# A change to a kernel

A Trainium2 kernel in raw Bass. Each change is traced through the code before it is run; then its result is given, and at the end why.

## The inputs

From the reference program:

~~~python
D_MODEL = 1024
BATCH = 1
SEQ = 512
DEPTH = 1
HEAD_DIM = D_MODEL // 16
RET_HEADS = 8
NSA_HEADS = 8
NSA_KV_GROUPS = 2
HEADS_PER_GROUP = NSA_HEADS // NSA_KV_GROUPS
RET_WIDTH = RET_HEADS * HEAD_DIM
NSA_WIDTH = NSA_HEADS * HEAD_DIM
MIX_WIDTH = RET_WIDTH + NSA_WIDTH
KV_WIDTH = NSA_KV_GROUPS * HEAD_DIM
RET_CHUNK = 128
RET_ROPE_BASE = 10000.0
NSA_ROPE_BASE = 500000.0
ROPE_DIM = HEAD_DIM // 4
CMP_BLOCK = 32
CMP_STRIDE = 16
CMP_HIDDEN = 256
SLC_BLOCK = 64
SLC_TOPK = 16
WINDOW = 512
NSA_QBLK = 64
NEG = -1e30
BIG = 1e9
EPS = 1e-6
SPLITS = (RET_WIDTH, RET_WIDTH, RET_WIDTH, RET_WIDTH, NSA_WIDTH, 6 * KV_WIDTH, 3 * NSA_HEADS, NSA_WIDTH)
PROJ_WIDTH = sum(SPLITS)
MLA_HEADS = 8
QK_NOPE = 64
QK_ROPE = 32
QK_HEAD = QK_NOPE + QK_ROPE
V_HEAD = 64
Q_LORA = 256
KV_LORA = 128
ROPE_THETA = 10000.0
Q_BLOCK = 128
RWKV_HEADS = 8
RWKV_HEAD = 64
RWKV_DIM = RWKV_HEADS * RWKV_HEAD
DECAY_LORA = 64
AAA_LORA = 64
GATE_LORA = 128
GN_EPS = 64e-5
PEER_HEADS = 8
TOPK = 16
def setup_inputs(seed=0):
    out = dict(first_inputs(seed))
    for name, value in second_inputs(seed + 1).items():
        if name != "x":
            out[name + "_2"] = value
    return out
def setup_inputs(seed=0):
    import zlib
    import numpy as np
    out = dict(_drawn_inputs(seed))
    spreads = {}
    factors = {'g_post': 3.475,
     'cmp_pe_k': 8.0,
     'cmp_w1_k': 3.345,
     'cmp_w2_k': 3.394,
     'cmp_pe_v': 8.0,
     'norm_mix_2': 5.172,
     'q_a_norm_2': 64.0,
     'w_uq_2': 19.383,
     'kv_a_norm_2': 64.0,
     'q_norm_2': 64.0,
     'k_norm_2': 64.0,
     'w_decay_up_2': 64.0,
     'w_aaa_up_2': 3.54,
     'aaa_base_2': 5.076,
     'k_k_2': 64.0,
     'k_a_2': 7.406,
     'r_k_2': 4.053,
     'ln_x_w_2': 64.0,
     'ln_x_b_2': 200.0,
     'norm_ffn_2': 37.6,
     'w_ukv_2': 4.844,
     'w_o_mla_2': 4.837,
     'decay_base_2': 8.0,
     'w_query_2': 8.0,
     'sub_keys1_2': 8.0,
     'sub_keys2_2': 8.0,
     'expert_down_2': 8.0,
     'expert_up_2': 8.0}
    for name, (base, spread) in spreads.items():
        noise = np.random.default_rng([zlib.crc32(name.encode()), seed]).standard_normal(out[name].shape)
        drawn = base * np.exp(spread * noise) if base else spread * noise
        out[name] = __import__('jax').numpy.asarray(drawn.astype(out[name].dtype))
    for name, factor in factors.items():
        out[name] = (out[name] * factor).astype(out[name].dtype)
    return out
~~~

## The kernel

This version passes the check below. Parts that the changes do not touch are left out, as marked.

~~~python
from contextlib import ExitStack
from dataclasses import dataclass
import numpy as np
import concourse.bass as bass
from concourse import mybir
F32 = mybir.dt.float32
F32R = mybir.dt.float32r
BF16 = mybir.dt.bfloat16
I32 = mybir.dt.int32
U32 = mybir.dt.uint32
ALU = mybir.AluOpType
ACT = mybir.ActivationFunctionType
AXX = mybir.AxisListType.X
ADD, SUB, MUL, MAX, MIN, EQ, POW = (ALU.add, ALU.subtract, ALU.mult, ALU.max, ALU.min, ALU.is_equal, ALU.pow)
P = 128
NT = 4
D = 1024
NJ = 8
H = 8
# ... lines 20 to 24 left out
NE_ = 24
# ... lines 26 to 76 left out
    def then_inc(self, sem, n):
        return self
# ... lines 79 to 84 left out
    def up(self, *key):
        self.n += self.step
        self.values[key] = self.n
        return self.sem, self.step
# ... lines 89 to 92 left out
    def now(self):
        return (self, self.n)
    def end(self):
        return (self, None)
# ... lines 97 to 100 left out
    def wait_ge(self, *values):
        for v in values:
            if v is None:
                continue
            s, n = v
            n = s.total if n is None else n
            if self.e is not None and self.seen.get(id(s), 0) < n:
                self.seen[id(s)] = n
                self.e.wait_ge(s.sem, n)
    def mark(self, name):
        self.marks[name] = [s.now() for s in self.sigs]
    def at(self, name):
        return self.marks.get(name, ()) if Eng.counting else self.marks[name]
# ... lines 114 to 124 left out
    def take(self, *key, at=None):
        if self.order is not None:
            prev = self.before.get(key)
        else:
            if at is None:
                at = self.turns[self.n] if self.turns else self.n % len(self.views)
                self.n += 1
            assert key not in self.used, key
            self.used.add(key)
            self.of[key] = at
            prev = self.held.get(at)
            self.held[at] = key
        if prev is None:
            return ()
        return self.back.get(prev, ()) if Eng.counting else self.back[prev]
    def __call__(self, *key):
        return self.views[self.of.get(key, 0) if Eng.counting else self.of[key]]
    def give(self, key, *values):
        self.back[key] = values
class Space:
    def __init__(self, ap, base, size):
        self.ap, self.at, self.end = ap, base, base + size
    def get(self, *shape):
        n = int(np.prod(shape))
        assert self.at + n <= self.end, (self.at, n, self.end)
        v = self.ap[:, self.at:self.at + n]
        self.at += n
        if len(shape) == 1:
            return v
        names = "abcd"[:len(shape)]
        return v.rearrange(f"p ({' '.join(names)}) -> p {' '.join(names)}",
                           **{names[k]: shape[k] for k in range(len(shape))})
# ... lines 157 to 160 left out
def tt(E, out_, a, b, op):
    return E.e.tensor_tensor(out_, a, b, op) if E.e else SKIP
def ts(E, out_, a, s1, s2, op0, op1=None):
    if not E.e:
        return SKIP
    return E.e.tensor_scalar(out_, a, s1, s2, op0, op1) if op1 is not None else E.e.tensor_scalar(out_, a, s1, None, op0)
def stt(E, out_, a, s, b, op0, op1):
    return E.e.scalar_tensor_tensor(out=out_, in0=a, scalar=s, in1=b, op0=op0, op1=op1) if E.e else SKIP
def red(E, out_, a, op, negate=None):
    return E.e.tensor_reduce(out_, a, AXX, op, negate=negate) if E.e else SKIP
def act(E, out_, a, f, **kw):
    return E.e.activation(out_, a, f, **kw) if E.e else SKIP
def cps(E, out_, a):
    return E.e.activation(out_, a, ACT.Copy) if E.e else SKIP
def cp(E, out_, a):
    return E.e.tensor_copy(out_, a) if E.e else SKIP
# ... lines 177 to 181 left out
    return E.e.matmul(out_, l, r, start=start, stop=stop) if E.e else SKIP
def dma(E, out_, in_):
    return E.e.dma_start(out_, in_) if E.e else SKIP
# ... lines 185 to 191 left out
    for _ in range(n):
        next(stream, None)
def drain(stream):
    for _ in stream:
        pass
def tr(E, out_, in_, ident):
    n = in_.shape[0]
    return E.e.transpose(out_, in_, ident[0:n, 0:n]) if E.e else SKIP
# ... lines 200 to 205 left out
def build(nc, A, out):
# ... lines 207 to 209 left out
    with ctx:
        T, V, S, G, Q = [Eng() for _ in range(5)]
# ... lines 212 to 216 left out
        def arrival(name):
            return Sig(ctx.enter_context(nc.semaphore(name)), 16)
# ... lines 219 to 228 left out
        nlow = 19816
        nph = alln - nlow
        hT_at, wslot_at, hi_at = 728, 7528, alln - 3 * 4096
        a_at, m_at = nlow + 8192, nlow + 16384
# ... lines 233 to 237 left out
        def rview(at, *shape):
            return Space(rpiece[at][:, :], 0, int(np.prod(shape))).get(*shape)
        root = Space(low[:, :], 0, nlow)
        cst = root.get(NCST)
        C = {}
# ... lines 243 to 246 left out
        ident = C["ident"]
# ... lines 248 to 250 left out
        hT = root.get(NJ, 512)
        gt1_2 = root.get(D)
        gt2_2 = root.get(D)
        colm = root.get(64)
# ... lines 255 to 261 left out
        whole = phase.rest()
        assert root.at == nlow
        hTl = rview(hT_at, NJ, 512)
        wlo = [rview(wslot_at + 4096 * i, 4096) for i in range(NW)]
        hTh = rview(hi_at, NJ, 512)
        whi = [rview(hi_at + 4096 * (i + 1), 4096) for i in range(2)]
        banks = [ctx.enter_context(nc.psum_tensor(f"ps{i}", [P, 512], F32))[:, :] for i in range(8)]
        ps, po = Slots(banks[0:6]), Slots(banks[6:8])
# ... lines 270 to 286 left out
        pem, dvem = steps(T, "pe_mod"), steps(V, "dve_mod")
        ct, cch = phase.get(32), phase.get(8)
        end = Space(high[:, :], nph - 1248, 1248)
        gcols = end.get(24 + 8 + 48 + 8 + 8)
        b1c, gp1, b2c, gp2, gp3 = (gcols[:, 0:24], gcols[:, 24:32], gcols[:, 32:80], gcols[:, 80:88], gcols[:, 88:96])
        posi = phase.get(16)
        pos = phase.get(16)
        G1 = phase.get(D)
# ... lines 295 to 304 left out
        MOD = [("col", "w_ada", w, 0, half, 8 * w) for w in range(2) for half in range(2)]
# ... lines 306 to 319 left out
        def q_mod(m):
            _, src, w, _, half, _ = MOD[m]
# ... lines 322 to 361 left out
        def v_mod_close(m):
            kind, _, _, _, half, to = MOD[m]
# ... lines 364 to 372 left out
        def v_finish_cols(base, bcol, bat, gp, dve, key):
            sh, sc = colm[:, base:base + 8], colm[:, base + 8:base + 16]
            V.wait_ge(dvem.now(), d_cols.end())
            tt(V, sh, sh, bcol[:, bat:bat + 8], ADD).then_inc(*dve.up("sh", key))
            tt(V, sc, sc, bcol[:, bat + 8:bat + 16], ADD).then_inc(*dve.up("sc", key))
            V.wait_ge(dve("sc", key))
            stt(V, sc, sc, 1.0, gp, ADD, MUL).then_inc(*dve.up("cols", key))
        def s_norm(t, x, xh, ss, sa, sg, *ready):
            S.wait_ge(*ready)
            act(S, xh[:, t, :], x[:, t, :], ACT.Square, accum_out=ss[:, t:t + 1]).then_inc(*sa.up("sq", t))
            if t % 2 == 0:
                S.wait_ge(sg("rms", t), sa("sq", t))
                act(S, xh[:, t, :], x[:, t, :], ACT.Copy, scale=ss[:, 4 + t:5 + t]).then_inc(*sa.up("xh", t))
        def v_norm(t, x, xh, ss, sa, sv, sg):
            r = ss[:, 4 + t:5 + t]
            V.wait_ge(sa("sq", t))
            ts(V, r, ss[:, t:t + 1], 1.0 / D, 1e-6, MUL, ADD).then_inc(*sv.up("ms", t))
            if t % 2:
                V.wait_ge(sg("rms", t))
                ts(V, xh[:, t, :], x[:, t, :], r, None, MUL).then_inc(*sv.up("xh", t))
        def g_norm(t, ss, sv, sg):
# ... lines 394 to 399 stand in the diff
                T.wait_ge(*ps.take("hT", st, j))
                b = ps("hT", st, j)
                for t in range(NT):
                    i = tr(T, b[:, t * P:(t + 1) * P], xh[:, t, j * P:(j + 1) * P], ident)
                i.then_inc(*sp.up("hT", j))
# ... lines 405 to 419 stand in the diff
                             (b2c, "b_ada_2_c"), (gp2, "norm_mix_2"), (gp3, "norm_ffn_2")):
                dma(Q, dst, A[src]).then_inc(*d_cols.up())
# ... lines 422 to 425 left out
        def act_start():
            S.wait_ge(d_cols.end())
            act(S, ct[:, 16:32], ct[:, 0:16], ACT.Tanh, scale=0.5).then_inc(*act0.up("tanh"))
# ... lines 429 to 435 left out
                cps(S, hT[:, j, :], ps("hT", 0, j)).then_inc(*act0.up("raw", j))
# ... lines 437 to 536 left out
        pe1, dve1, act1, pool1 = four("mix1")
        d_c1, d_cw = arrival("c1"), arrival("cmpw")
        ph = phase.rest()
# ... lines 540 to 548 left out
        mix = ph.get(NT, D)
# ... lines 550 to 567 left out
        st = ph.get(64)
# ... lines 569 to 578 left out
        def tok(t):
            return slice(t * P, (t + 1) * P)
# ... lines 581 to 621 left out
        def g_rope_part(sg, tm, key, x, n, half, cosa, sina, *ready, parts=P):
            u = tm(*key)[0:parts, 0:n * 4 * half].rearrange("p (a n h) -> p a n h", a=4, n=n)
            c_, s_ = bx(cosa, 1, (parts, n, half)), bx(sina, 1, (parts, n, half))
            x1, x2 = x[:, :, 0:half], x[:, :, half:2 * half]
# ... lines 626 to 674 left out
        def pe_ret(t):
            for e in range(2):
                T.wait_ge(act1("turn", "rq", t), act1("turn", "rk", t), *ps.take("rs", t, e))
                rows, b = slice(64 * e, 64 * e + 64), ps("rs", t, e)
# ... lines 679 to 766 left out
        def s_kv(t):
# ... lines 768 to 771 left out
            for kind in range(3):
                src = a[:, kind * 128:(kind + 1) * 128].rearrange("p (g d) -> p g d", g=2)
# ... lines 774 to 777 left out
            src = b[:, 0:128].rearrange("p (g d) -> p g d", g=2)
# ... lines 779 to 902 left out
        pe2, dve2, act2, pool2 = four("nsa")
        d_g1b, d_xt, d_xs1 = arrival("g1b"), arrival("xt"), arrival("xs1")
# ... lines 905 to 917 left out
        sm = a1.get(2, 64)
        att = a1.get(2, 512)
        au = a1.get(2, 512)
        G1b = kc2[0].rearrange("p a b -> p (a b)")[:, 0:D]
        xt = a1.get(NT, D)
# ... lines 923 to 949 left out
        def v_compress(late):
            V.wait_ge(d_cw.end())
            for x in range(2):
                for g in range(2):
                    for aa in range(2):
                        src = kc2[x][:, g, 1 + 16 * aa:1 + 16 * aa + 512].rearrange(
# ... lines 956 to 990 left out
        class Attn:
# ... lines 992 to 997 left out
                b = ps("S", self.sp, i)
# ... lines 999 to 1020 left out
                red(V, it.nmx, ps("S", self.sp, i)[:, 0:n], MAX, negate=True).then_inc(*self.sv.up("max", i))
# ... lines 1022 to 1024 left out
            def s_feed(self, i):
# ... lines 1026 to 1030 left out
                act(S, self.ring[i % 3][0][:, 0:n], ps("S", self.sp, i)[:, 0:n], ACT.Exp, bias=it.nmx, scale=it.scale,
                    accum_out=it.sum).then_inc(*self.sa.up("exp", i))
                ps.give(("S", self.sp, i), self.sa.now())
            def back(self, E, i):
                it = self.items[i]
                n = (it.t + 1) * P
                sig = self.sa if E is S else self.sv
# ... lines 1038 to 1087 left out
        for t in range(NT):
            for kind in range(2):
                for h in range(H):
                    rows, g, sv_ = slice(64 * (h % 2), 64 * (h % 2) + 64), h // 4, sm[:, t % 2, :]
                    at = 16 + 24 * kind
                    nsa_items.append(Head(
                        t, h, len(nsa_items), (t, kind), nqT[rows, h // 2, tok(t)], KT[rows, kind, g, 0:(t + 1) * P],
                        lambda kb, kind=kind, g=g: vs[:, kind, kb, g * 64:g * 64 + 64],
                        sv_[:, at + h:at + h + 1], sv_[:, at + 8 + h:at + 9 + h], 1.0, tuple))
        nsa = Attn(nsa_items, ring_a, pe2, dve2, act2)
        def pe_compressed(t, stage):
            if stage == 0:
                for e in range(2):
                    T.wait_ge(dve2("kcT"), *ps.take("cs", t, e))
                    rows, b = slice(64 * e, 64 * e + 64), ps("cs", t, e)
# ... lines 1103 to 1124 left out
                    tt(V, sc8.rearrange("p (a e) n -> p e a n", e=2)[:, e], halves(ps("cs", t, e), 4, 32),
                       bx(K1["cneg"][:, t * 32:t * 32 + 32], 1, (P, 4, 32)), ADD).then_inc(*dve2.up())
# ... lines 1127 to 1151 left out
        def v_weigh(it):
            if it.h < H - 1:
                return
            t, kind = it.bank
            sv_, at = sm[:, t % 2, :], 16 + 24 * kind
            gv = gl[:, t, :].rearrange("p (h c) -> p h c", c=3)
            u, b = au[:, (2 * t + kind) % 2, :], po(pe2, t, kind)
# ... lines 1159 to 1161 left out
            stt(V, sv_[:, at + 16:at + 24], sv_[:, at + 16:at + 24], 0.25, gv[:, :, 1 + kind], MUL, MUL).then_inc(*dve2.up())
            V.wait_ge(dve2.now(), pe2("O", it.i))
            if t:
# ... lines 1165 to 1174 stand in the diff
            tt(G, att[:, t % 2, :], att[:, t % 2, :], au[:, (2 * t + kind) % 2, :], ADD).then_inc(*pool2.up("att", t, kind))
            if kind == 1:
                G.wait_ge(pool2("att", t, 1), dve1("silu", "sg2", t))
# ... lines 1178 to 1185 stand in the diff
                if it.t == 0 and at < 4:
                    compressed(0, at)
                if it.t + 1 < NT and at in (5, 7, 9, 11):
# ... lines 1189 to 1200 left out
        def pool_nsa(late):
            g_rope_part(pool2, tmps, ("kc", 0), kcs[0:64], 2, 8, trig[0:64, 4, 0, 0:8], trig[0:64, 4, 1, 0:8],
                        act2("kcs"), parts=64)
            G.wait_ge(dve2("flat", 1))
            dma(G, G1b, A["g_post"].partition_broadcast(P)).then_inc(*d_g1b.up())
            dma(G, xt, A["x"].rearrange("(t p) d -> p t d", p=P)).then_inc(*d_xt.up())
            step(late, 16)
            nsa_run(G, nothing, g_weigh, late)
# ... lines 1209 to 1271 stand in the diff
                m = ss2[:, 0, t:t + 1]
                G.wait_ge(dve3("oms", t))
                tt(G, m, m, nhalf[:, 0:1], POW).then_inc(*pool3.up("orms", t))
                g_norm(t, sm[:, 1, :], dve3, pool3)
            meet(G, "out1")
        def sp_out1():
            for n in range(2):
                q_weights(("out1", n), (jn, rows8(A["w_out"][:, n * 512:n * 512 + 512])))
        pe4, dve4, act4, pool4 = four("mla")
        d_nrm, d_psz = arrival("nrm"), arrival("psz")
        d_ps = [arrival("ps0"), arrival("ps1")]
        ph = whole.rest()
# ... lines 1284 to 1296 left out
        sq = m2.get(2, H, 96)
# ... lines 1298 to 1312 left out
                    x = mm(T, ps("ps", i)[:, 0:n], hT[:, j, tok(t)], w[:, j, :], j == 0, j == NJ - 1)
# ... lines 1314 to 1322 left out
                cps(S, pst[:, i % 2, 0:n], ps("ps", i)[:, 0:n]).then_inc(*act4.up("ps", i))
# ... lines 1324 to 1344 left out
        def attend(E, done=nothing):
# ... lines 1346 to 1441 left out
        def v_qk_norm(t):
            q_, k_ = qk[:, t % 2, 0], qk[:, t % 2, 1]
            ms = mst[:, t, 8:32]
# ... lines 1445 to 1483 left out
        def pool_mla():
# ... lines 1485 to 1495 left out
            for t in range(NT):
                q_, k_ = qk[:, t % 2, 0], qk[:, t % 2, 1]
                ms = mst[:, t, 8:32]
# ... lines 1499 to 1641 left out
            mm(T, ps("up", t, 0), loT[0:64, 0], wup[0:64, 0:512], True, True).then_inc(*pe5.up())
            mm(T, ps("up", t, 1), loT[64:128, 0], wup[64:128, 0:512], True, True).then_inc(*pe5.up())
            mm(T, ps("up", t, 2), loT[:, 1], wup[:, 512:1024], True, True).then_inc(*pe5.up("up", t))
        def v_up(t):
            V.wait_ge(pe5("up", t), d_row.end())
            tt(V, L, ps("up", t, 0), dbase, ADD).then_inc(*dve5.up())
            ps.give(("up", t, 0), dve5.now())
            tt(V, a_, ps("up", t, 1), abase, ADD).then_inc(*dve5.up("up", t))
# ... lines 1650 to 1654 left out
            cps(S, gs[t % 2], ps("up", t, 2)).then_inc(*act5.up("g", t))
# ... lines 1656 to 1808 left out
                    i = mm(T, ps("sa", t, c)[rw, tok(p)], WT[:, c, p], Tc[:, p], True, True)
# ... lines 1810 to 1817 left out
                    b = ps("st", t, c)
# ... lines 1819 to 1836 left out
                tt(V, SA[rw, :], ps("sa", t, c)[rw, :], U[rw, :], ADD).then_inc(*dve5.up("sa", t, c))
# ... lines 1838 to 1841 left out
                    tt(V, Tn, Tc, v4(ps("st", t, c)), ADD).then_inc(*dve5.up("Tn", t, c))
# ... lines 1843 to 1972 left out
        def dve_rwkv():
# ... lines 1974 to 2041 left out
                step(between, 4)
                state = dve_state(t)
# ... lines 2044 to 2055 stand in the diff
            side = first_tile(S)
            for i, _ in enumerate(attend(S)):
                step(side, FIRST_AT.count(i))
# ... lines 2059 to 2064 left out
            for t in range(NT):
# ... lines 2066 to 2098 left out
                cps(S, U, ps("u", t)).then_inc(*act5.up("u", t))
                ps.give(("u", t), act5.now())
                S.wait_ge(pe5("wt", t))
                for c in range(2):
                    cps(S, WT[:, c], v64(ps("wt", t, c))).then_inc(*act5.up("wt", t))
# ... lines 2104 to 2109 left out
                step(between, 2)
                state = act_state(t)
            step(state, 3)
# ... lines 2113 to 2119 stand in the diff
            s_block(0)
            drain(gates)
        def pool_rwkv():
# ... lines 2123 to 2187 left out
        actw, dvew, poolw = steps(S, "act_split"), steps(V, "dve_split"), steps(G, "pool_split")
        HI = Slots(whi)
        STREAM = [rows8(A[nm]) for nm in ("w_o_mla_2", "w_o_rwkv_2")]
        STREAM += [rows8(A["w_out_2"][:, n * 512:n * 512 + 512]) for n in range(2)]
        STREAM += [rows8(A["w_query_2"][:, n * 512:n * 512 + 512]) for n in range(4)]
        FIRST_DOWN = len(STREAM)
# ... lines 2194 to 2197 left out
        DOWN_AT, UP_AT = {}, {}
# ... lines 2199 to 2205 left out
        def low_of(i):
            return (G, poolw) if 5 <= i < FIRST_MAIN else (V, dvew)
        def q_block(i):
            src = STREAM[i]
# ... lines 2210 to 2216 left out
        def s_block(k):
            S.wait_ge(loaded("s", k), *HI.take("s", k))
            for x, c in enumerate(CHUNKS):
                cps(S, HI("s", k)[:, c], W("s", k)[:, c]).then_inc(*actw.up(k, x))
        def low_block(E, k):
            for x, c in enumerate(CHUNKS):
                E.wait_ge(actw(k, x))
                tt(E, wlo[W.of.get(("s", k), 0)][:, c], W("s", k)[:, c], HI("s", k)[:, c].bitcast(F32), SUB).then_inc(
                    *low_of(k)[1].up(k, x))
        def s_enter(i):
            if i + 1 < len(STREAM):
                s_block(i + 1)
# ... lines 2229 to 2237 stand in the diff
        def mm3(out_, lh, ll, rh, rl, start, stop):
            mm(T, out_, lh, rh, start, False)
            mm(T, out_, lh, rl, False, False)
            return mm(T, out_, ll, rh, False, stop)
        def up_chunk(b, wh, wl, m):
            c = slice(m * P, (m + 1) * P)
            for j in range(NJ):
                i = mm3(b, wh[:, j, c], wl[:, j, c], hTh[:, j, :], hTl[:, j, :], j == 0, j == NJ - 1)
            return i
        pe6, dve6, act6, pool6 = four("out2")
        d_gate = [arrival("gate0"), arrival("gate1")]
        d_or, d_x2, d_xs2 = arrival("or"), arrival("x2"), arrival("xs2")
        ph = Space(high[:, :], NT * 512, hi_at - nlow - NT * 512)
        xt6 = ph.get(NT, D)
# ... lines 2252 to 2260 stand in the diff
            return slice(n * 512, n * 512 + 512)
        def pe_split_into(w):
            src = omla if w == 0 else orr
            for j in range(4):
                T.wait_ge(*ps.take("oT", w, j), d_or.end() if w else None)
                for t in range(NT):
# ... lines 2267 to 2320 stand in the diff
                for n in range(2):
                    if n and not w:
                        low_enter(V, w)
                    for t in range(NT):
                        b, gate = ps("o2", w, n, t), gates_[w][:, t, half(n)]
# ... lines 2326 to 2344 stand in the diff
        def act_out2():
# ... lines 2346 to 2361 stand in the diff
        def pool_out2():
            G.wait_ge(d_y.end())
            dma(G, orr, oro.rearrange("(t p) d -> p t d", p=P)).then_inc(*d_or.up())
            for n in range(2):
                for t in range(NT):
                    G.wait_ge(dve6("o2", 1, n, t))
                    m = mix6[:, t, half(n)]
                    tt(G, m, m, gates_[1][:, t, half(n)], ADD).then_inc(*pool6.up("mix", n, t))
            G.wait_ge(dve6("o2", 0, 1, NT - 1))
# ... lines 2371 to 2381 stand in the diff
        def sp_out2(gates):
            sp_end(NT - 1)
            for E in ALL:
# ... lines 2385 to 2387 left out
            drain(gates)
            q_block(1)
            Q.wait_ge(d_gt[0].end(), d_gt[1].end())
# ... lines 2391 to 2406 stand in the diff
        sk = early.get(2, P)
        qT = early.get(16, 512)
        sb_ = early.get(2, 16, P)
# ... lines 2410 to 2418 left out
        UST = Slots(ustb, [(u, m) for u in range(NE_) for m in range(4)])
        def pe_early():
            for u in range(NE_):
                wh, wl = pe_enter(FIRST_DOWN + u, NJ)
                for m in range(4):
# ... lines 2424 to 2428 left out
                    if m < 3:
                        wh, wl = pe_enter(FIRST_DOWN + u, NJ)
        def act_early():
            for u in range(NE_):
                s_enter(FIRST_DOWN + u)
                for m in range(4):
                    S.wait_ge(pee(u, m), *UST.take(u, m))
                    act(S, UST(u, m), ps("early", u, m), ACT.Gelu_apprx_tanh).then_inc(*acte.up(u, m))
# ... lines 2437 to 2442 left out
                    yield
        def sp_early():
            for u in range(NE_):
# ... lines 2446 to 2453 stand in the diff
                T.wait_ge(act7("q", 3, 3), d_sk.end(), *ps.take("sc", t, n))
                for m in range(4):
                    i = mm(T, ps("sc", t, n)[:, m * P:(m + 1) * P], qT[:, 4 * n + m, tok(t)], sk[:, m % 2, :], True, True)
                i.then_inc(*pe7.up("sc", t, n))
        def s_scores(t):
            if t >= 2:
                S.wait_ge(dve7("i2", t - 2, "sub", 15))
            for n in range(4):
                S.wait_ge(pe7("sc", t, n))
                cps(S, sb_[:, t % 2, 4 * n:4 * n + 4, :], v4(ps("sc", t, n))).then_inc(*act7.up("sc", t, n))
                ps.give(("sc", t, n), act7.now())
        def v_top16(t, what, n, src, vals, idx, side):
# ... lines 2466 to 2468 left out
            for m in range(n):
                V.wait_ge(dve7("v1", t, what, m))
                top8_at(V, idx(m)[:, 0:8], vals(m)[:, 0:8], src(m)).then_inc(*dve7.up("i1", t, what, m))
            step(side)
            for m in range(n):
                V.wait_ge(dve7("i1", t, what, m))
                top8_off(V, src(m), vals(m)[:, 0:8], src(m), NEGF).then_inc(*dve7.up("off", t, what, m))
            step(side)
            for m in range(n):
                V.wait_ge(dve7("off", t, what, m))
                top8(V, vals(m)[:, 8:16], src(m)).then_inc(*dve7.up("v2", t, what, m))
            step(side)
            for m in range(n):
                V.wait_ge(dve7("v2", t, what, m))
                top8_at(V, idx(m)[:, 8:16], vals(m)[:, 8:16], src(m)).then_inc(*dve7.up("i2", t, what, m))
# ... lines 2484 to 2495 stand in the diff
        def pe_ids(t):
            T.wait_ge(dve7("gate", t), *ps.take("ids", t))
            for w in range(3):
                i = tr(T, ps("ids", t)[:, tok(w)], ids[:, w, :], ident)
            i.then_inc(*pe7.up("ids", t))
        def s_ids(t):
            S.wait_ge(pe7("ids", t))
            cps(S, hkT[:, :, tok(t)], ps("ids", t)[:, 0:384].rearrange("p (a b) -> p a b", a=3)).then_inc(*act7.up("ids", t))
# ... lines 2504 to 2516 left out
                cps(S, hTh[:, j, :], hT[:, j, :]).then_inc(*actw.up("hTh", j, 1))
# ... lines 2518 to 2541 left out
        def dve_top(side):
# ... lines 2543 to 2547 left out
            def rows(x):
# ... lines 2549 to 2687 left out
        UNITS = [(u,) for u in ORDER]
        GB = Slots([ls.get(NTB, 4, TB) for _ in range(2)], UNITS)
        assert ls.at == a_at - nlow
        AB = Slots([ls.get(4, 512) for _ in range(4)], UNITS)
        Al = [rview(a_at + 2048 * i, 4, 512) for i in range(4)]
        assert ls.at == m_at - nlow
        AH = Slots([rview(m_at + 2048 * i, 4, 512) for i in range(2)], UNITS)
        xo = Space(high[:, :], a_at - nlow, 4096).get(NT, D)
        def g_fetch(u):
            k = GB.of[u,]
            G.wait_ge(*GB.take(u))
            dma(G, GB(u).rearrange("p b a t -> p b (a t)"), gd_[:, :, 4 * u:4 * u + 4, :].rearrange("b p a t -> p b (a t)")).then_inc(
# ... lines 2700 to 2706 stand in the diff
            for m in range(4):
                a = AB(u)[:, m, :]
                V.wait_ge(d_a[AB.of[u,]](u) if u < NE_ else act9("gelu", u, m))
                a4 = a.rearrange("p (b t) -> p b t", b=NTB)
                tt(V, a4, a4, GB(u)[:, :, m, :], MUL).then_inc(*dve9.up("gated", u, m))
                V.wait_ge(act9("hi", u, m))
                tt(V, Al[AB.of[u,]][:, m, :], a, AH(u)[:, m, :].bitcast(F32), SUB).then_inc(*dve9.up("lo", u, m))
            GB.give((u,), dve9.now())
        def s_gates(u):
            S.wait_ge(*AH.take(u))
            for m in range(4):
                S.wait_ge(dve9("gated", u, m))
                cps(S, AH(u)[:, m, :], AB(u)[:, m, :]).then_inc(*act9.up("hi", u, m))
        def pe_compute(u):
            wh, wl = pe_enter(DOWN_AT[u], NJ)
# ... lines 2722 to 2731 left out
        def pe_sum(u):
            wh, wl = pe_enter(UP_AT[u], 4)
            T.wait_ge(dve9("lo", u, 3))
            for t in range(NT):
                for n in range(2):
                    T.wait_ge(*ps.take("y", u, t, n))
                    for m in range(4):
                        i = mm3(ps("y", u, t, n), AH(u)[:, m, tok(t)], Al[AB.of[u,]][:, m, tok(t)], wh[:, m, half(n)],
                                wl[:, m, half(n)], m == 0, m == 3)
                    i.then_inc(*pe9.up("y", u, t, n))
            pe_leave(UP_AT[u], pe9)
            AB.give((u,), pe9.now())
# ... lines 2744 to 2750 stand in the diff
                    V.wait_ge(pe9("y", u, t, n))
                    if before is None:
                        cp(V, y, ps("y", u, t, n)).then_inc(*dve9.up("y", u, t, n))
# ... lines 2754 to 2760 left out
        def late(u):
            return u is not None and u >= NE_
# ... lines 2763 to 2876 left out
        for _ in range(2):
# ... lines 2878 to 2937 left out
    A = {}
    for name, (shape, dt) in shapes.items():
        A[name] = nc.dram_tensor("in_" + name, shape, dt, kind="ExternalInput").ap()
    for name, shape in (("xs", (512, D)), ("ps", (513, RW)), ("orw", (512, 512)), ("gd", (16, P, P, 32)), ("gt", (2, P, NT, D)), ("au", (NE_, P, 2048))):
        A[name] = nc.dram_tensor("scratch_" + name, shape, F32, kind="Internal").ap()
# ... lines 2943 to 2952 left out
~~~

## The check

Each version is built for the chip and then run in the instruction-level simulator with its race detector on. The run must end, and the outputs must be finite and agree with the reference within bounds. A version can fail by a data race, a semaphore race, a deadlock, NaN or inf, wrong values, a read of memory that it has not written, or a refusal by the build. The simulator fills memory that was never written with NaN and refuses most reads of bytes that still belong to an earlier tile. The race detector takes semaphore waits and drains, with what follows from them, as order. Queue order serves between TensorE's matmuls and transposes, except in the row-tile case below; on another engine it does not order a compute instruction's write after an earlier compute instruction's read, whatever the distance. It also counts as data races, when nothing orders them, two engines on one PSUM bank and 32-partition quadrant, reads included; two matmuls from different row tiles of one tiling mode into one bank and quadrant; and two Pool instructions in which different Q7 cores both read or both write the same 16 partitions, the cores being counted from each operand's start partition. A wait on an engine's compute instruction covers its earlier compute instructions. Most reads of SBUF or PSUM bytes last written under another tensor's name are refused, padding included.

## Change 1, to the kernel above

~~~diff
--- before.py
+++ after.py
@@ -394,6 +394,36 @@
             r = ss[:, 4 + t:5 + t]
             G.wait_ge(sv("ms", t))
             tt(G, r, r, nhalf[:, 0:1], POW).then_inc(*sg.up("rms", t))
+        def s_norm_last(x, xh, ss, sa, sg, *ready):
+            t = NT - 1
+            for n in range(2):
+                h = slice(n * 512, n * 512 + 512)
+                S.wait_ge(ready[n])
+                act(S, xh[:, t, h], x[:, t, h], ACT.Square, accum_out=ss[:, 8 + n:9 + n]).then_inc(*sa.up("sq", t, n))
+            S.wait_ge(sg("rms", t), sa("sq", t, 1))
+            act(S, xh[:, t, 0:512], x[:, t, 0:512], ACT.Copy, scale=ss[:, 4 + t:5 + t]).then_inc(*sa.up("xh", t))
+        def v_norm_last(x, xh, ss, sa, sv, sg):
+            t = NT - 1
+            r = ss[:, 4 + t:5 + t]
+            V.wait_ge(sa("sq", t, 0))
+            ts(V, ss[:, 8:9], ss[:, 8:9], D * 1e-6, None, ADD).then_inc(*sv.up("ms0", t))
+            V.wait_ge(sa("sq", t, 1), sv("ms0", t))
+            ts(V, r, ss[:, 9:10], ss[:, 8:9], 1.0 / D, ADD, MUL).then_inc(*sv.up("ms", t))
+            V.wait_ge(sg("rms", t))
+            ts(V, xh[:, t, 512:1024], x[:, t, 512:1024], r, None, MUL).then_inc(*sv.up("xh", t))
+        def row_bank(st, j):
+            return po if st and j in (0, NJ - 1) else ps
+        def pe_rows(name, st, src, sp, ready):
+            for t in range(NT):
+                for j in range(NJ):
+                    T.wait_ge(*ready(t, j // 4))
+                    if t == 0:
+                        T.wait_ge(*row_bank(st, j).take(name, st, j))
+                    i = tr(T, row_bank(st, j)(name, st, j)[:, tok(t)], src[:, t, j * P:(j + 1) * P], ident)
+                    if t == NT - 1:
+                        i.then_inc(*sp.up(name, j))
+        def normed(sa, sv):
+            return lambda t, n: [(sv if (n if t == NT - 1 else t % 2) else sa)("xh", t)]
         def pe_hT(xh, st, sp, sa, sv):
             T.wait_ge(*[(sv if t % 2 else sa)("xh", t) for t in range(NT)], d_cst.end())
             for j in range(NJ):
@@ -405,15 +435,15 @@
         def s_hT(st, base, sp, sa, cols):
             for j in range(1, NJ, 2):
                 S.wait_ge(sp("hT", j), cols)
-                act(S, hT[:, j, :], ps("hT", st, j), ACT.Identity, scale=colm[:, base + 8 + j:base + 9 + j],
+                act(S, hT[:, j, :], row_bank(st, j)("hT", st, j), ACT.Identity, scale=colm[:, base + 8 + j:base + 9 + j],
                     bias=colm[:, base + j:base + j + 1]).then_inc(*sa.up("hT", j))
-                ps.give(("hT", st, j), sa.now())
+                row_bank(st, j).give(("hT", st, j), sa.now())
         def v_hT(st, base, sp, sv, cols):
             for j in range(0, NJ, 2):
                 V.wait_ge(sp("hT", j), cols)
-                ts(V, hT[:, j, :], ps("hT", st, j), colm[:, base + 8 + j:base + 9 + j], colm[:, base + j:base + j + 1],
+                ts(V, hT[:, j, :], row_bank(st, j)("hT", st, j), colm[:, base + 8 + j:base + 9 + j], colm[:, base + j:base + j + 1],
                    MUL, ADD).then_inc(*sv.up("hT", j))
-                ps.give(("hT", st, j), sv.now())
+                row_bank(st, j).give(("hT", st, j), sv.now())
         def sp_start():
             dma(Q, cst, A["cst"]).then_inc(*d_cst.up())
             for dst, src in ((ct[:, 0:8], "c"), (ct[:, 8:16], "c_2"), (b1c, "b_ada_c"), (gp1, "g_pre"),
@@ -1165,10 +1195,17 @@
                 V.wait_ge(pool2("att", t - 1, kind))
             tt(V, h3(u), halves(b, H, 64), bx(sv_[:, at + 16:at + 24], 2, (P, H, 64)), MUL).then_inc(*dve2.up("weighed", t, kind))
             po.give((pe2, t, kind), dve2.now())
+            if (t, kind) == (NT - 1, 1):
+                V.wait_ge(dve2("weighed", t, 1), pool2("att", t, 0))
+                tt(V, att[:, t % 2, :], att[:, t % 2, :], u, ADD).then_inc(*dve2.up("att", t, 1))
+                V.wait_ge(dve2("att", t, 1))
+                tt(V, mix[:, t, 512:1024], mix[:, t, 512:1024], att[:, t % 2, :], MUL).then_inc(*dve2.up("mixed", t))
         def g_weigh(it):
             if it.h < H - 1:
                 return
             t, kind = it.bank
+            if (t, kind) == (NT - 1, 1):
+                return
             G.wait_ge(dve2("weighed", t, kind), dve2("co", t))
             if kind:
                 G.wait_ge(pool2("att", t, 0))
@@ -1178,8 +1215,14 @@
                 tt(G, mix[:, t, 512:1024], mix[:, t, 512:1024], att[:, t % 2, :], MUL).then_inc(*pool2.up("mixed", t))
         def nothing(*_):
             pass
+        def v_ready_out1():
+            V.wait_ge(dvem.now(), d_g1b.end())
+            tt(V, G1, G1, G1b, MUL).then_inc(*dve2.up("G1"))
+            v_finish_cols(16, b2c, 0, gp2, dve2, 1)
         def nsa_run(E, compressed, done, late):
             for i, it in enumerate(nsa_items):
+                if E is V and i == 48:
+                    v_ready_out1()
                 for _ in nsa.feed(E, i, done):
                     step(late)
                 at = i % 16
@@ -1209,63 +1252,65 @@
         pe3, dve3, act3, pool3 = four("out1")
         y2 = mix
         ss2 = sm
-        def pe_into_hT(src, st, sp, *ready):
-            T.wait_ge(*ready)
-            for j in range(NJ):
-                T.wait_ge(*ps.take("into", st, j))
-                for t in range(NT):
-                    i = tr(T, ps("into", st, j)[:, tok(t)], src[:, t, j * P:(j + 1) * P], ident)
-                i.then_inc(*sp.up("into", j))
-        def into_hT(E, st, sp, sig, *ready):
+        def into_hT(E, st, sp, sig):
             for j in range(1 if E is V else 0, NJ, 2):
-                E.wait_ge(sp("into", j), *ready)
-                (cps if E is S else cp)(E, hT[:, j, :], ps("into", st, j)).then_inc(*sig.up("into", j))
-                ps.give(("into", st, j), sig.now())
+                E.wait_ge(sp("into", j))
+                (cps if E is S else cp)(E, hT[:, j, :], row_bank(st, j)("into", st, j)).then_inc(*sig.up("into", j))
+                row_bank(st, j).give(("into", st, j), sig.now())
+        def mixed(t, n):
+            return [(dve2 if t == NT - 1 else pool2)("mixed", t) if n else pool1("gated", t)]
         def pe_out1():
-            pe_into_hT(mix, 1, pe3, *[pool2("mixed", t) for t in range(NT)], *[pool1("gated", t) for t in range(NT)])
-            T.wait_ge(act3("into", 6), dve3("into", 7))
+            pe_rows("into", 1, mix, pe3, mixed)
             for t in range(NT):
                 for n in range(2):
                     T.wait_ge(loaded("out1", n), *ps.take("out1", t, n))
                     w = jn(W("out1", n))
                     for j in range(NJ):
+                        T.wait_ge((dve3 if j % 2 else act3)("into", j))
                         i = mm(T, ps("out1", t, n), hT[:, j, tok(t)], w[:, j, :], j == 0, j == NJ - 1)
                     i.then_inc(*pe3.up("out1", t, n))
             for n in range(2):
                 W.give(("out1", n), pe3.now())
-            pe_hT(mix, 1, pe3, act3, dve3)
+            pe_rows("hT", 1, mix, pe3, normed(act3, dve3))
             meet(T, "out1")
         def dve_out1():
-            V.wait_ge(dvem.now(), d_g1b.end())
-            tt(V, G1, G1, G1b, MUL).then_inc(*dve3.up("G1"))
-            v_finish_cols(16, b2c, 0, gp2, dve3, 1)
             into_hT(V, 1, pe3, dve3)
             for t in range(NT):
                 for n in range(2):
                     cs = slice(n * 512, n * 512 + 512)
-                    V.wait_ge(act3("osq", t, n), dve3("G1"))
+                    V.wait_ge(pe3("out1", t, n), dve2("G1"))
                     tt(V, y2[:, t, cs], ps("out1", t, n), G1[:, cs], MUL).then_inc(*dve3.up("y2", t, n))
-                    ps.give(("out1", t, n), dve3.now())
+                    ps.give(("out1", t, n), dve3.now(), act3("osq", t, n))
+                    if n == 0:
+                        s0 = ss2[:, 0, 8 + 2 * t:9 + 2 * t]
+                        V.wait_ge(act3("osq", t, 0))
+                        ts(V, s0, s0, D * 1e-6, None, ADD).then_inc(*dve3.up("oms0", t))
                 m = ss2[:, 0, t:t + 1]
-                tt(V, m, ss2[:, 0, 8 + 2 * t:9 + 2 * t], ss2[:, 0, 9 + 2 * t:10 + 2 * t], ADD).then_inc(*dve3.up())
-                V.wait_ge(dve3.now())
-                ts(V, m, m, 1.0 / D, 1e-6, MUL, ADD).then_inc(*dve3.up("oms", t))
+                V.wait_ge(act3("osq", t, 1), dve3("oms0", t))
+                ts(V, m, ss2[:, 0, 9 + 2 * t:10 + 2 * t], s0, 1.0 / D, ADD, MUL).then_inc(*dve3.up("oms", t))
                 V.wait_ge(pool3("orms", t), dve3("y2", t, 1), d_xt.end())
-                stt(V, xt[:, t, :], y2[:, t, :], m, xt[:, t, :], MUL, ADD).then_inc(*dve3.up("x1", t))
-                v_norm(t, xt, mix, sm[:, 1, :], act3, dve3, pool3)
-            v_hT(1, 16, pe3, dve3, dve3("cols", 1))
+                if t < NT - 1:
+                    stt(V, xt[:, t, :], y2[:, t, :], m, xt[:, t, :], MUL, ADD).then_inc(*dve3.up("x1", t))
+                    v_norm(t, xt, mix, sm[:, 1, :], act3, dve3, pool3)
+            for n in range(2):
+                cs = slice(n * 512, n * 512 + 512)
+                stt(V, xt[:, t, cs], y2[:, t, cs], m, xt[:, t, cs], MUL, ADD).then_inc(*dve3.up("x1", t, n))
+            v_norm_last(xt, mix, sm[:, 1, :], act3, dve3, pool3)
+            v_hT(1, 16, pe3, dve3, dve2("cols", 1))
             meet(V, "out1")
         def act_out1():
             into_hT(S, 1, pe3, act3)
-            S.wait_ge(pool2("mixed", NT - 1))
+            S.wait_ge(dve2("mixed", NT - 1))
             for t in range(NT):
                 for n in range(2):
                     S.wait_ge(pe3("out1", t, n), act3.now())
                     act(S, au[:, 0, :], ps("out1", t, n), ACT.Square,
                         accum_out=ss2[:, 0, 8 + 2 * t + n:9 + 2 * t + n]).then_inc(*act3.up("osq", t, n))
-                s_norm(t, xt, mix, sm[:, 1, :], act3, pool3, dve3("x1", t))
+                if t < NT - 1:
+                    s_norm(t, xt, mix, sm[:, 1, :], act3, pool3, dve3("x1", t))
+            s_norm_last(xt, mix, sm[:, 1, :], act3, pool3, dve3("x1", t, 0), dve3("x1", t, 1))
             dma(S, A["xs"].rearrange("(t p) d -> p t d", p=P), xt).then_inc(*d_xs1.up())
-            s_hT(1, 16, pe3, act3, dve3("cols", 1))
+            s_hT(1, 16, pe3, act3, dve2("cols", 1))
             meet(S, "out1")
         def pool_out1():
             for t in range(NT):
@@ -2044,12 +2089,11 @@
             drain(state)
             V.mark("matrices")
             V.wait_ge(dve5.now())
-            v_split_copy(0)
+            v_split_low(0)
             v_mean(NT - 1)
             v_var(NT - 1)
             v_end(NT - 1)
             meet(V, "rwkv")
-            v_split_low(0)
             low_block(V, 0)
         def act_rwkv():
             gates = act_gates()
@@ -2113,7 +2157,6 @@
             step(gates, 8)
             drain(state)
             S.mark("rwkv")
-            S.wait_ge(*V.at("matrices"))
             s_split_into(0)
             step(gates, 8)
             meet_marked(S, "rwkv")
@@ -2229,9 +2272,12 @@
         def low_enter(E, i):
             if i + 1 < len(STREAM) and low_of(i + 1)[0] is E:
                 low_block(E, i + 1)
-        def pe_enter(i, rows):
-            T.wait_ge(low_of(i)[1](i, 3))
+        def pe_enter(i, rows, whole=True):
+            if whole:
+                T.wait_ge(low_of(i)[1](i, 3))
             return [x.rearrange("p (j n) -> p j n", j=rows) for x in (HI("s", i), wlo[W.of.get(("s", i), 0)])]
+        def pe_chunk(i, x):
+            T.wait_ge(low_of(i)[1](i, x))
         def pe_leave(i, sig):
             W.give(("s", i), sig.now())
             HI.give(("s", i), sig.now())
@@ -2252,9 +2298,9 @@
         mix6 = ph.get(NT, D)
         orr = ph.get(NT, 512)
         assert ph.at == a_at - nlow + 4096
-        oT = [ph.get(4, 512) for _ in range(2)]
+        ph.get(2, 4, 512)
         oTl = [rview(a_at + 4096 + 2048 * i, 4, 512) for i in range(2)]
-        oTh = [rview(nlow, 4, 512), rview(a_at + 2048, 4, 512)]
+        oTh = [rview(nlow, 4, 512), oTl[0]]
         ss6 = ph.get(16)
         gates_ = [xt6, Space(high[:, :], hi_at - nlow, 4096).get(NT, D)]
         def half(n):
@@ -2267,54 +2313,55 @@
                     i = tr(T, ps("oT", w, j)[:, tok(t)], src[:, t, j * P:(j + 1) * P], ident)
                 i.then_inc(*pe6.up("oT", w, j))
         def s_split_into(w):
-            for j in (0, 2):
-                S.wait_ge(pe6("oT", w, j))
-                cps(S, oT[w][:, j, :], ps("oT", w, j)).then_inc(*act6.up("oT", w, j))
-                ps.give(("oT", w, j), act6.now())
-            S.wait_ge(pe6("oT", w, 3))
             for j in range(4):
-                S.wait_ge((dve6 if j % 2 else act6)("oT", w, j))
-                cps(S, oTh[w][:, j, :], oT[w][:, j, :]).then_inc(*act6.up("oTh", w, j))
-        def v_split_copy(w):
-            for j in (1, 3):
-                V.wait_ge(pe6("oT", w, j))
-                cp(V, oT[w][:, j, :], ps("oT", w, j)).then_inc(*dve6.up("oT", w, j))
-                ps.give(("oT", w, j), dve6.now())
+                S.wait_ge(pe6("oT", w, j if w else 3))
+                cps(S, oTh[w][:, j, :], ps("oT", w, j)).then_inc(*act6.up("oTh", w, j))
         def v_split_low(w):
             for j in range(4):
                 V.wait_ge(act6("oTh", w, j))
-                tt(V, oTl[w][:, j, :], oT[w][:, j, :], oTh[w][:, j, :].bitcast(F32), SUB).then_inc(*dve6.up("oTl", w, j))
+                tt(V, oTl[w][:, j, :], ps("oT", w, j), oTh[w][:, j, :].bitcast(F32), SUB).then_inc(*dve6.up("oTl", w, j))
+                ps.give(("oT", w, j), dve6.now())
+        def s_split_rows():
+            for j in range(NJ):
+                S.wait_ge(pe6("into", j))
+                cps(S, hTh[:, j, :], row_bank(2, j)("into", 2, j)).then_inc(*actw.up("hTh", j, 0))
+        def v_split_rows():
+            for j in range(NJ):
+                V.wait_ge(actw("hTh", j, 0))
+                tt(V, hTl[:, j, :], row_bank(2, j)("into", 2, j), hTh[:, j, :].bitcast(F32), SUB).then_inc(*dvew.up("hTl", j, 0))
+                row_bank(2, j).give(("into", 2, j), dvew.now())
         def pe_out2():
             for w in range(2):
                 if w:
                     pe_split_into(w)
-                wh, wl = pe_enter(w, 4)
-                T.wait_ge(dve6("oTl", w, 3))
+                wh, wl = pe_enter(w, 4, whole=False)
                 for n in range(2):
                     for t in range(NT):
                         T.wait_ge(*ps.take("o2", w, n, t))
                         for j in range(4):
+                            T.wait_ge(dve6("oTl", w, j))
+                            pe_chunk(w, j)
                             i = mm3(ps("o2", w, n, t), oTh[w][:, j, tok(t)], oTl[w][:, j, tok(t)], wh[:, j, half(n)],
                                     wl[:, j, half(n)], j == 0, j == 3)
                         i.then_inc(*pe6.up("o2", w, n, t))
                 pe_leave(w, pe6)
-            pe_into_hT(mix6, 2, pe6, *[pool6("mix", n, t) for n in range(2) for t in range(NT)])
+            pe_rows("into", 2, mix6, pe6, lambda t, n: [pool6("mix", n, t)])
             for n in range(2):
-                wh, wl = pe_enter(2 + n, NJ)
+                wh, wl = pe_enter(2 + n, NJ, whole=False)
                 for t in range(NT):
                     T.wait_ge(*ps.take("x3", n, t))
                     for j in range(NJ):
                         T.wait_ge(dvew("hTl", j, 0))
+                        pe_chunk(2 + n, j // 2)
                         i = mm3(ps("x3", n, t), hTh[:, j, tok(t)], hTl[:, j, tok(t)], wh[:, j, :], wl[:, j, :], j == 0, j == NJ - 1)
                     i.then_inc(*pe6.up("x3", n, t))
                 pe_leave(2 + n, pe6)
-            pe_hT(mix6, 3, pe6, act6, dve6)
+            pe_rows("hT", 3, mix6, pe6, normed(act6, dve6))
             meet(T, "out2")
             T.wait_ge(d_xs2.end())
         def dve_out2():
             for w in range(2):
                 if w:
-                    v_split_copy(w)
                     v_split_low(w)
                     low_enter(V, w)
                 V.wait_ge(d_gate[w].end())
@@ -2326,19 +2373,19 @@
                         V.wait_ge(pe6("o2", w, n, t))
                         stt(V, gate if w else mix6[:, t, half(n)], gate, 1.0, b, ADD, MUL).then_inc(*dve6.up("o2", w, n, t))
                         ps.give(("o2", w, n, t), dve6.now())
-            into_hT(V, 2, pe6, dve6)
-            for j in range(NJ):
-                V.wait_ge(actw("hTh", j, 0))
-                tt(V, hTl[:, j, :], hT[:, j, :], hTh[:, j, :].bitcast(F32), SUB).then_inc(*dvew.up("hTl", j, 0))
+            v_split_rows()
             for n in range(2):
                 low_enter(V, 2 + n)
                 for t in range(NT):
+                    if n == 1 and t:
+                        v_norm(t - 1, xt6, mix6, ss6, act6, dve6, pool6)
                     V.wait_ge(pe6("x3", n, t), pe6("into", NJ - 1))
                     stt(V, mix6[:, t, half(n)], ps("x3", n, t), 0.5, gt1_2[:, half(n)], MUL, MUL).then_inc(*dve6.up("x3", n, t))
                     ps.give(("x3", n, t), dve6.now())
-                    if n == 1 and t:
-                        v_norm(t - 1, xt6, mix6, ss6, act6, dve6, pool6)
-            v_norm(NT - 1, xt6, mix6, ss6, act6, dve6, pool6)
+            x = xt6[:, NT - 1, half(1)]
+            V.wait_ge(dve6("x3", 1, NT - 1), d_x2.end())
+            tt(V, x, x, mix6[:, NT - 1, half(1)], ADD).then_inc(*dve6.up("sum"))
+            v_norm_last(xt6, mix6, ss6, act6, dve6, pool6)
             v_hT(3, 32, pe6, dve6, dve4("cols", 2))
             meet(V, "out2")
             V.wait_ge(d_xs2.end())
@@ -2346,16 +2393,13 @@
             s_enter(0)
             s_split_into(1)
             s_enter(1)
-            into_hT(S, 2, pe6, act6)
-            for j in range(NJ):
-                S.wait_ge((dve6 if j % 2 else act6)("into", j))
-                cps(S, hTh[:, j, :], hT[:, j, :]).then_inc(*actw.up("hTh", j, 0))
+            s_split_rows()
             for n in range(2):
                 s_enter(2 + n)
                 for t in range(NT):
                     if n == 1 and t:
                         s_norm(t - 1, xt6, mix6, ss6, act6, pool6, pool6("x3", 1, t - 1))
-            s_norm(NT - 1, xt6, mix6, ss6, act6, pool6, pool6("x3", 1, NT - 1))
+            s_norm_last(xt6, mix6, ss6, act6, pool6, pool6("x3", 0, NT - 1), dve6("sum"))
             s_hT(3, 32, pe6, act6, dve4("cols", 2))
             meet(S, "out2")
             S.wait_ge(d_xs2.end())
@@ -2371,11 +2415,12 @@
             dma(G, xt6, A["xs"].rearrange("(t p) d -> p t d", p=P)).then_inc(*d_x2.up())
             for n in range(2):
                 for t in range(NT):
-                    G.wait_ge(dve6("x3", n, t), d_x2.end())
-                    x = xt6[:, t, half(n)]
-                    tt(G, x, x, mix6[:, t, half(n)], ADD).then_inc(*pool6.up("x3", n, t))
                     if n == 1 and t:
                         g_norm(t - 1, ss6, dve6, pool6)
+                    if (n, t) != (1, NT - 1):
+                        G.wait_ge(dve6("x3", n, t), d_x2.end())
+                        x = xt6[:, t, half(n)]
+                        tt(G, x, x, mix6[:, t, half(n)], ADD).then_inc(*pool6.up("x3", n, t))
             g_norm(NT - 1, ss6, dve6, pool6)
             meet(G, "out2")
             G.wait_ge(d_xs2.end())
@@ -2391,16 +2436,16 @@
             dma(Q, gates_[1], A["gt"][1]).then_inc(*d_gate[1].up())
             for i in range(4):
                 q_enter(i)
-            Q.wait_ge(*[pool6("x3", n, t) for n in range(2) for t in range(NT)])
+            Q.wait_ge(pool6("x3", 1, NT - 2), dve6("sum"))
             dma(Q, A["xs"].rearrange("(t p) d -> p t d", p=P), xt6).then_inc(*d_xs2.up())
             Q.wait_ge(d_xs2.end())
         pe7, dve7, act7, pool7 = four("top")
         pee, acte = steps(T, "pe_early"), steps(S, "act_early")
         d_sk = arrival("sk")
-        d_au = [arrival("u0"), arrival("u1")]
+        d_au = [arrival(f"u{i}") for i in range(4)]
         ph = Space(high[:, :], 0, hi_at - nlow)
         hkT = ph.get(3, 512)
-        ustb = [ph.get(512) for _ in range(2)]
+        ustb = [ph.get(512) for _ in range(4)]
         ids = ph.get(3, P)
         early0 = ph.at
         early = ph.rest()
@@ -2446,8 +2491,8 @@
                 q_enter(FIRST_DOWN + u)
                 for m in range(4):
                     Q.wait_ge(acte(u, m))
-                    dma(Q, A["au"][u][:, half(m)], UST(u, m)).then_inc(*d_au[m % 2].up(u, m))
-                    UST.give((u, m), d_au[m % 2](u, m))
+                    dma(Q, A["au"][u][:, half(m)], UST(u, m)).then_inc(*d_au[m].up(u, m))
+                    UST.give((u, m), d_au[m](u, m))
                     yield
         def pe_scores(t):
             for n in range(4):
@@ -2484,12 +2529,13 @@
             step(side)
         def pe_query():
             for n in range(4):
-                wh, wl = pe_enter(4 + n, NJ)
+                wh, wl = pe_enter(4 + n, NJ, whole=False)
                 for m in range(4):
                     T.wait_ge(*ps.take("query", n, m))
                     c = slice(m * P, (m + 1) * P)
                     for j in range(NJ):
                         T.wait_ge(dvew("hTl", j, 1))
+                        pe_chunk(4 + n, j // 2)
                         i = mm3(ps("query", n, m), wh[:, j, c], wl[:, j, c], hTh[:, j, :], hTl[:, j, :], j == 0, j == NJ - 1)
                     i.then_inc(*pe7.up("q", n, m))
                 pe_leave(4 + n, pe7)
@@ -2700,7 +2746,7 @@
                 *d_g[k].up(u))
             if u < NE_:
                 k = AB.of[u,]
-                G.wait_ge(d_au[0](u, 2), d_au[1](u, 3), *AB.take(u))
+                G.wait_ge(*[d_au[m](u, m) for m in range(4)], *AB.take(u))
                 dma(G, AB(u).rearrange("p m t -> p (m t)"), A["au"][u]).then_inc(*d_a[k].up(u))
         def v_gates(u):
             V.wait_ge(d_g[GB.of[u,]](u))
@@ -2744,7 +2790,7 @@
             AH.give((u,), pe9.now())
         def v_sum(u, before):
             if before is None:
-                V.wait_ge(d_au[0].end(), d_au[1].end())
+                V.wait_ge(*[d.end() for d in d_au])
             for t in range(NT):
                 for n in range(2):
                     y = Y[:, t, half(n)]
~~~

### Trace

1. Hunks in order.
 - Norm helpers: adds `s_norm_last`, `v_norm_last`, `row_bank` (banks `po` for j 0 and 7, `ps` for the rest), `pe_rows` and `normed`.
 - `s_hT`/`v_hT`: banks now come from `row_bank`.
 - `v_weigh`/`g_weigh`: item (3,1) of `att` and `mix` moves from G to V.
 - `nsa_run`: `v_ready_out1` runs on V at i == 48 (`G1`, `colm[16:32]`).
 - out1: row-wise transposes, per-j waits, `y2` waits changed, `oms0` added, last row split.
 - rwkv end: `v_split_low(0)` moves before the meeting; S loses `V.at("matrices")`.
 - `pe_enter(..., whole=False)` and `pe_chunk` add per-chunk waits.
 - out2: `oT` copy removed, `oTh[1]` becomes `oTl[0]`, splits read PSUM directly, last sum goes to V.
 - early: `ustb` 2 to 4, `d_au` 2 to 4; `g_fetch`, `v_sum` and `pe_query` follow.

2. `pe_rows`, bank use. Eight groups are open at once: j=1..6 take the six `ps` banks, j=0 and 7 the two `po` banks. At t=0 each is taken; at t=1 columns 128:256 are written, and at t=3 columns 384:512, followed by `i.then_inc(*sp.up(name, j))`. Readers wait `sp(name, j)`, so no reader meets a writer on the bank. Do eight open groups damage each other through `has_written`? They are transposes in separate banks or columns and nothing accumulates, so no.

3. Readiness of `mix` in out1. For j 0..3, `mixed` gives `pool1("gated", t)`; for j 4..7 it gives `pool2("mixed", t)`, or `dve2("mixed", 3)` at t=3. These match columns 0:512 and 512:1024.

4. V takes over (3,1). V waits `dve2("weighed", 3, 1), pool2("att", 3, 0)`. The latter covers G's wait on `dve2("co", 3)`. G formerly also waited `dve1("silu", "sg2", t)`. Can V read a `mix` half that its own silu has not finished? The wait on `dve2("att", t, 1)`, a later V instruction, covers earlier V ones. G returns early for (3,1), so nobody doubles the product.

5. S in out1 overwrites `au[:, 0, :]`. G's last read of that slot is for (3,0), slot (2*3+0)%2 = 0. S waits `dve2("mixed", 3)`, which follows V's wait on `pool2("att", 3, 0)`; ordered.

6. `v_ready_out1` at item 48 of 64. It waits `dvem.now()`, which counts only what V has emitted so far. Whether all of `G1` and `colm[16:32]` is emitted by then depends on lines that are left out. The question stays open and carries no verdict.

7. out1 body, trip t=0, n=0. PE ends the bank with `i.then_inc(*pe3.up("out1", t, n))`.
 - V: `V.wait_ge(pe3("out1", t, n), dve2("G1"))`, then `tt(V, y2[:, t, cs], ps("out1", t, n), G1[:, cs], MUL)`.
 - S: `S.wait_ge(pe3("out1", t, n), act3.now())`, then `act(S, au[:, 0, :], ps("out1", t, n), ACT.Square, ...)`.
 
 Both read the same 2 KiB bank on all 128 partitions. Does anything order them? The old V wait was `act3("osq", t, n)`, which put V's read after S's; it is gone. The new `V.wait_ge(act3("osq", t, 0))` stands after the `tt`, ahead of `ts` on `s0`. S has no wait on `dve3("y2", t, n)`; its `act3.now()` is its own count. `dve2("G1")` was met back in the attention phase. Nothing orders the two reads in either direction.

8. Could other edges order later trips? At t=0, n=1, V has passed `osq(0,0)`, and S has only its own `osq(0,0)` plus PE's `out1(0,1)`; the pair on bank (0,1) is again unordered. At t=1, S has waited `dve3("x1", 0)` in `s_norm`, which orders V's tile 0 work, not V's read of bank (1,0). At t=3, n=1 the waits have the same shape. So all eight banks carry the pair. `ps.give(("out1", t, n), dve3.now(), act3("osq", t, n))` gives both finishes to the next owner, which protects PE reuse only. The Trainium skill's PSUM page says a ScalarE read with a VectorE read on one bank and quadrant raises PSUM_COLLISION, and the check counts it as a data race.

9. Is the write of `y2` over `mix` safe? `pe3("out1", 0, 0)` covers PE's earlier transposes of `mix`; yes.

10. The split in out2 shows the contrast: S writes `oTh` from the bank, and V waits `act6("oTh", w, j)` before reading the same bank; ordered. `oTh[1]` lies on `oTl[0]`, read by the w=0 matmuls. S waits `pe6("oT", 1, j)`, issued by PE after them. `s_split_rows`/`v_split_rows` use the same chain through `actw("hTh", j, 0)`.

11. Removal of `V.at("matrices")` before S writes `oTh[0]` at `nlow`: S still waits `pe6("oT", 0, 3)`. What V reads there lies in left-out lines; undecided.

12. Chunk waits: `pe_chunk(w, j)` for four rows, j // 2 for eight, within the four increments of `low_block`. Four `UST` slots: (u, m) follows (u-1, m), and `d_au[m]` has one DMA in flight, because S must take the slot after `d_au[m](u-1, m)`. The space after `early0` cannot be totalled from the printed lines.

13. Last norm: `s_norm_last` adds squares per half; V forms (s1 + s0 + D*1e-6)/D, equal to mean plus 1e-6. Values agree.

14. Ranking: the S/V pair on each `out1` bank lacks order in the code itself, and comes before any out2 question. The item-48 question is earlier but rests on unseen lines. The expected failure is a PSUM bank race in `dve_out1` against `act_out1`.

Verdict before the run: it fails with a data race (chance of passing: 4 in 100).

### Result

The version failed with a data race.

~~~text
PsumBankConflict: PSUM bank conflict (core 0): Activation READ(ps0) and the earlier DVE READ(ps0) both use PSUM bank 0, partitions 0-31, and nothing orders them: the earlier instruction is DVE instruction #420 and engine Activation is only synchronized with DVE instructions through #419.
Prior Instruction I-4874 : DVE TensorTensor wait:S[pe_out1]>=9 out=[dt.float32@high_set+3196:[[33392, 128], [1, 512]]] in=[dt.float32@ps0_set:[[512, 128], [1, 512]], dt.float32@high_set+72:[[33392, 128], [1, 512]]] op=AluOpType.mult  update:S[dve_out1]++1
Current Instruction I-2041 : ACT Activation wait:S[act_out1]>=4 out=[dt.float32@high_set+26464:[[33392, 128], [1, 512]], dt.float32@high_set+25320:[[33392, 128], [1, 1]]] in=[dt.float32@ps0_set:[[512, 128], [1, 512]], 0, 1, 0] func=ActivationFunctionType.Square  update:S[act_out1]++1
~~~

## Trying a fix

Step 7 found it: DVE #420 is the first `y2` product, waiting `pe_out1` >= 9, and the Activation Square waits only `act_out1` >= 4, both on `ps0`. The repair must order the two reads; restoring V's wait on `act3("osq", t, n)` covers all eight trips.

~~~diff
--- before.py
+++ after.py
@@ -1279,5 +1279,5 @@
                 for n in range(2):
                     cs = slice(n * 512, n * 512 + 512)
-                    V.wait_ge(pe3("out1", t, n), dve2("G1"))
+                    V.wait_ge(act3("osq", t, n), dve2("G1"))
                     tt(V, y2[:, t, cs], ps("out1", t, n), G1[:, cs], MUL).then_inc(*dve3.up("y2", t, n))
                     ps.give(("out1", t, n), dve3.now(), act3("osq", t, n))
~~~

Each Square waits for its matmuls and each product for its Square, so both orders hold. No cycle arises: S needs V's `x1` only after both Squares of a tile. No count or space changes. The remaining risk is a fault hidden behind this one, chiefly S writing `oTh[0]` without `V.at("matrices")`, whose neighbours are left out. The printed out2 splits and last norm look ordered, so passing is likely. Chance of passing: 86 in 100.

The patched version passed the check.

The run confirms that ordering each product after its Square removes the last fault the check sees; the patched version was not run on a chip. The patch cures the fault and gives up the forbidden overlap of two reads of one bank. The cause's "waits only `act_out1` >= 4" is false: the code reads `S.wait_ge(pe3("out1", t, n), act3.now())`, so the Square waits for its matmuls as well, and the message prints only one of its two waits. The later `V.wait_ge(act3("osq", t, 0))` is now redundant.

## Why change 1 failed

The deciding rule comes from the check: two engines on one PSUM bank and quadrant need an order, reads included. Before the change, `V.wait_ge(act3("osq", t, n), dve3("G1"))` supplied it, since V's read followed S's. The entry in `ps.give` guards the bank's next owner alone.

A chip is exposed too: the Trainium skill's PSUM page reports PSUM_COLLISION for ScalarE reads against VectorE reads on one bank and quadrant, mostly with wrong data. This kernel on a chip is not run.

The trace in hindsight. The forecast was right, and step 7 decided it. Step 8 is false in "all eight banks carry the pair": `ps` is `Slots(banks[0:6])`, so the eight (t, n) pairs fall on six banks; its claim that the pairs have no order stands. Steps 6, 11 and 12 left doubts resting on omitted lines: the emission of `G1` and `colm[16:32]` before item 48, the dropped `V.at("matrices")` wait, and space for four `ustb` slots. The patched version keeps those lines and passes, so the check settles them, though the first two not for the chip.

To carry over. When a PSUM reader's wait is changed from the completion of a reader on another engine to the producer's, check that something still orders the two reads, one way or the other, if they touch the same bank and quadrant. A release that lists both protects only the next owner.
